# A change to a kernel

A Trainium2 kernel in Tile. Each change is traced through the code before it is run; then its result is given, and at the end why.

## The reference

~~~python
import jax, jax.numpy as jnp
from jax import lax
import numpy as np
D_MODEL = 2048
BATCH = 1
SEQ = 256
DEPTH = 2
CHUNK = 64
N_MIXERS = 2
EPS = 1e-6
GLA_HEADS = 4
GLA_DK = D_MODEL // 2
GLA_DV = D_MODEL
GLA_DK_HEAD = GLA_DK // GLA_HEADS
GLA_DV_HEAD = GLA_DV // GLA_HEADS
GLA_GATE_RANK = 16
GLA_TAU = 16.0
GLA_IN = 2 * GLA_DK + 2 * GLA_DV + GLA_GATE_RANK
SGU_WIDTH = D_MODEL
SGU_BLOCK = 128
SGU_GROUPS = 8
SGU_GROUP_DIM = SGU_WIDTH // SGU_GROUPS
SGU_IN = 3 * SGU_WIDTH
N_GLA_LAYERS = (DEPTH + 1) // 2
N_SGU_LAYERS = DEPTH // 2
kernel_name = "hybrid_gla_sgu_sandwich_trunk"
def rmsnorm(x, gain):
    xf = x.astype(jnp.float32)
    y = xf * lax.rsqrt(jnp.mean(xf * xf, axis=-1, keepdims=True) + EPS)
    return (y * gain.astype(jnp.float32)).astype(x.dtype)
def gla_mixer(h, w_in, w_gate2, b_gate, o_gain, w_out):
    B, S, _ = h.shape
    nc = S // CHUNK
    proj = h @ w_in
    q, k, v, g, glr = jnp.split(
        proj, [GLA_DK, 2 * GLA_DK, 2 * GLA_DK + GLA_DV, 2 * GLA_DK + 2 * GLA_DV], axis=-1)
    log_a = jax.nn.log_sigmoid((glr @ w_gate2 + b_gate).astype(jnp.float32)) / GLA_TAU
    def to_chunks(t, dh):
        return t.astype(jnp.float32).reshape(B, nc, CHUNK, GLA_HEADS, dh).transpose(1, 0, 3, 2, 4)
    qc = to_chunks(q, GLA_DK_HEAD) * (GLA_DK_HEAD ** -0.5)
    kc = to_chunks(k, GLA_DK_HEAD)
    vc = to_chunks(v, GLA_DV_HEAD)
    la = to_chunks(log_a, GLA_DK_HEAD)
    bcum = jnp.cumsum(la, axis=3)
    b_end = bcum[:, :, :, -1:, :]
    k_dec = kc * jnp.exp(b_end - bcum)
    decay = jnp.exp(b_end[:, :, :, 0, :])
    def step(state, xs):
        q_i, k_i, v_i, d_i = xs
        state = state * d_i[..., None] + jnp.einsum('bhck,bhcv->bhkv', k_i, v_i)
        return state, jnp.einsum('bhck,bhkv->bhcv', q_i, state)
    s0 = jnp.zeros((B, GLA_HEADS, GLA_DK_HEAD, GLA_DV_HEAD), jnp.float32)
    _, o = lax.scan(step, s0, (qc, k_dec, vc, decay))
    o = o.transpose(1, 0, 3, 2, 4).reshape(B, S, GLA_HEADS, GLA_DV_HEAD)
    o = o * lax.rsqrt(jnp.mean(o * o, axis=-1, keepdims=True) + EPS)
    o = o.reshape(B, S, GLA_DV) * o_gain.astype(jnp.float32)
    o = o.astype(h.dtype) * jax.nn.silu(g)
    return o @ w_out
def sgu_mixer(h, w_in, ln_gain, ln_bias, w_spatial, b_spatial, w_out):
    B, S, _ = h.shape
    nb = S // SGU_BLOCK
    proj = h @ w_in
    u, v, g = jnp.split(proj, 3, axis=-1)
    u = jax.nn.gelu(u)
    vf = jax.nn.gelu(v).astype(jnp.float32)
    mu = jnp.mean(vf, axis=-1, keepdims=True)
    var = jnp.mean(jnp.square(vf - mu), axis=-1, keepdims=True)
    vn = (vf - mu) * lax.rsqrt(var + EPS) * ln_gain.astype(jnp.float32) + ln_bias.astype(jnp.float32)
    vn = vn.reshape(B, nb, SGU_BLOCK, SGU_GROUPS, SGU_GROUP_DIM)
    pos_chunk = jnp.arange(SGU_BLOCK) // CHUNK
    mask = pos_chunk[:, None] >= pos_chunk[None, :]
    ws = jnp.where(mask[None], w_spatial, 0).astype(jnp.float32)
    vs = jnp.einsum('gij,bnjgd->bnigd', ws, vn) \
        + b_spatial.astype(jnp.float32).T[None, None, :, :, None]
    vs = vs.reshape(B, S, SGU_WIDTH).astype(h.dtype)
    return (u * vs * jax.nn.silu(g)) @ w_out
def setup_inputs(seed: int = 0) -> dict:
    key = jax.random.key(seed)
    ks = jax.random.split(key, 15)
    f32 = jnp.float32
    nrm = lambda k, shape, scale: jax.random.normal(k, shape, f32) * scale
    return {
        "x": nrm(ks[0], (BATCH, SEQ, D_MODEL), 1.0),
        "norm_pre": 1.0 + nrm(ks[1], (DEPTH, D_MODEL), 0.02),
        "norm_post": 1.0 + nrm(ks[2], (DEPTH, D_MODEL), 0.02),
        "gla_w_in": nrm(ks[3], (N_GLA_LAYERS, D_MODEL, GLA_IN), D_MODEL ** -0.5),
        "gla_w_gate2": nrm(ks[4], (N_GLA_LAYERS, GLA_GATE_RANK, GLA_DK), GLA_GATE_RANK ** -0.5),
        "gla_b_gate": nrm(ks[5], (N_GLA_LAYERS, GLA_DK), 0.1),
        "gla_o_gain": 1.0 + nrm(ks[6], (N_GLA_LAYERS, GLA_DV), 0.02),
        "gla_w_out": nrm(ks[7], (N_GLA_LAYERS, GLA_DV, D_MODEL), GLA_DV ** -0.5),
        "sgu_w_in": nrm(ks[8], (N_SGU_LAYERS, D_MODEL, SGU_IN), D_MODEL ** -0.5),
        "sgu_ln_gain": 1.0 + nrm(ks[9], (N_SGU_LAYERS, SGU_WIDTH), 0.02),
        "sgu_ln_bias": nrm(ks[10], (N_SGU_LAYERS, SGU_WIDTH), 0.02),
        "sgu_w_spatial": nrm(ks[11], (N_SGU_LAYERS, SGU_GROUPS, SGU_BLOCK, SGU_BLOCK), SGU_BLOCK ** -0.5),
        "sgu_b_spatial": 1.0 + nrm(ks[12], (N_SGU_LAYERS, SGU_GROUPS, SGU_BLOCK), 0.1),
        "sgu_w_out": nrm(ks[13], (N_SGU_LAYERS, SGU_WIDTH, D_MODEL), SGU_WIDTH ** -0.5),
    }
def reference(x, norm_pre, norm_post, gla_w_in, gla_w_gate2, gla_b_gate, gla_o_gain,
              gla_w_out, sgu_w_in, sgu_ln_gain, sgu_ln_bias, sgu_w_spatial, sgu_b_spatial,
              sgu_w_out):
    for i in range(DEPTH):
        h = rmsnorm(x, norm_pre[i])
        j = i // N_MIXERS
        if i % N_MIXERS == 0:
            y = gla_mixer(h, gla_w_in[j], gla_w_gate2[j], gla_b_gate[j], gla_o_gain[j], gla_w_out[j])
        else:
            y = sgu_mixer(h, sgu_w_in[j], sgu_ln_gain[j], sgu_ln_bias[j], sgu_w_spatial[j],
                          sgu_b_spatial[j], sgu_w_out[j])
        x = x + rmsnorm(y, norm_post[i])
    return x
_drawn_inputs = setup_inputs
def setup_inputs(seed=0):
    import zlib
    import numpy as np
    out = dict(_drawn_inputs(seed))
    spreads = {}
    factors = {}
    for name, (base, spread) in spreads.items():
        noise = np.random.default_rng([zlib.crc32(name.encode()), seed]).standard_normal(out[name].shape)
        drawn = base * np.exp(spread * noise) if base else spread * noise
        out[name] = __import__('jax').numpy.asarray(drawn.astype(out[name].dtype))
    for name, factor in factors.items():
        out[name] = (out[name] * factor).astype(out[name].dtype)
    return out
~~~

## The kernel

This version passes the check below.

~~~python
from contextlib import ExitStack
import concourse.bass as bass
import concourse.tile as tile
from concourse import mybir
from concourse.masks import make_identity
from concourse._compat import with_exitstack
F32 = mybir.dt.float32
F32R = mybir.dt.float32r
BF16 = mybir.dt.bfloat16
AF = mybir.ActivationFunctionType
ALU = mybir.AluOpType
PSUM = bass.MemoryType.PSUM
P = 128
EPS = 1e-6
CHUNK = 64
HEADS = 4
RANK = 16
TAU = 16.0
GROUPS = 8
KC = 2
LAG = 4
AHEAD = 4
WARM = 16
SLOTS = 22
RAWS = 4
SPLITS = 6
@with_exitstack
def trunk(
    ctx: ExitStack,
    tc: tile.TileContext,
    x: bass.AP,
    norm_pre: bass.AP,
    norm_post: bass.AP,
    gla_w_in: bass.AP,
    gla_w_gate2: bass.AP,
    gla_b_gate: bass.AP,
    gla_o_gain: bass.AP,
    gla_w_out: bass.AP,
    sgu_w_in: bass.AP,
    sgu_ln_gain: bass.AP,
    sgu_ln_bias: bass.AP,
    sgu_w_spatial: bass.AP,
    sgu_b_spatial: bass.AP,
    sgu_w_out: bass.AP,
    out: bass.AP,
):
    nc = tc.nc
    D = x.shape[2]
    KT = D // P
    NT = x.shape[1] // P
    DK = D // 2
    NJ = DK // P
    JH = NJ // HEADS
    DV = D // HEADS
    GD = D // GROUPS
    xf = x[0]
    of = out[0]
    C = CHUNK
    S4 = [P, 4, NT * P]
    const = ctx.enter_context(tc.tile_pool(name="const", bufs=1))
    slots = ctx.enter_context(tc.tile_pool(name="slots", bufs=SLOTS))
    wraw = ctx.enter_context(tc.tile_pool(name="wraw", bufs=RAWS))
    wsp = ctx.enter_context(tc.tile_pool(name="wsp", bufs=SPLITS))
    gains = ctx.enter_context(tc.tile_pool(name="gains", bufs=3))
    work = ctx.enter_context(tc.tile_pool(name="work", bufs=5))
    stat = ctx.enter_context(tc.tile_pool(name="stat", bufs=1))
    acc = ctx.enter_context(tc.tile_pool(name="acc", bufs=4, space=PSUM))
    tps = ctx.enter_context(tc.tile_pool(name="tps", bufs=2, space=PSUM))
    aux = ctx.enter_context(tc.tile_pool(name="aux", bufs=2, space=PSUM))
    def small(name, n=1):
        return stat.tile([P, n], F32, name=name, tag=name)
    def slot(shape, dtype, name):
        return slots.tile(shape, dtype, name=name, tag="slot")
    def w512(name, dtype=F32):
        return work.tile([P, 512], dtype, name=name, tag="w512")
    def load(parts, c):
        w = sum(n for _, _, n in parts)
        raw = wraw.tile([P, KC, w], F32, name="raw", tag="raw")
        at = 0
        for src, c0, n in parts:
            nc.sync.dma_start(
                raw[:, :, at : at + n],
                src[c * KC * P : (c + 1) * KC * P, c0 : c0 + n].rearrange("(a p) n -> p a n", p=P),
            )
            at += n
        return raw
    def split(raw):
        shape = [P, KC, raw.shape[2]]
        hi = wsp.tile(shape, F32R, name="whi", tag="whi")
        lo = wsp.tile(shape, F32R, name="wlo", tag="wlo")
        nc.scalar.copy(hi, raw)
        nc.vector.tensor_tensor(lo, raw, hi.bitcast(F32), op=ALU.subtract)
        return hi, lo
    NS = KT // KC
    class Stream:
        def __init__(self, groups, boundaries):
            self.groups = groups
            self.steps = [(g, c) for g in range(len(groups)) for c in range(NS)]
            self.raw, self.split, self.ps, self.live = {}, {}, {}, []
            n = len(self.steps)
            self.order = []
            i = 0
            turns = [b * NS + d for b in boundaries for d in (-LAG, 0) if b * NS + d < n]
            while i < n:
                m = LAG if i in turns else 1
                self.order += [(i + d, t) for t in range(NT) for d in range(m)]
                i += m
        def load(self, i):
            if i < len(self.steps) and i not in self.raw:
                g, c = self.steps[i]
                self.raw[i] = load(self.groups[g]["parts"], c)
        def fetch(self, i):
            if i < len(self.steps) and i not in self.split:
                self.load(i)
                self.split[i] = split(self.raw[i])
        def start(self, gen):
            if gen is not None:
                self.live.append([0, gen])
        def advance(self):
            for e in list(self.live):
                if e[0] > 0:
                    e[0] -= 1
                    continue
                try:
                    e[0] = (next(e[1]) or 1) - 1
                except StopIteration:
                    self.live.remove(e)
        def part(self, i, t):
            g, c = self.steps[i]
            grp = self.groups[g]
            w = sum(n for _, _, n in grp["parts"])
            if c == 0:
                self.ps[g, t] = acc.tile([P, 512], F32, name="acc", tag="acc")
            pt = self.ps[g, t][:, :w]
            ah, al = grp["lhs"]()
            sl = slice(t * P, (t + 1) * P)
            wh, wl = self.split[i]
            for k in range(KC):
                kt = c * KC + k
                xh, xl = ah[kt // 4][:, kt % 4, sl], al[kt // 4][:, kt % 4, sl]
                nc.tensor.matmul(pt, xh, wh[:, k, :], start=kt == 0, stop=False)
                nc.tensor.matmul(pt, xh, wl[:, k, :], start=False, stop=False)
                nc.tensor.matmul(pt, xl, wh[:, k, :], start=False, stop=kt == KT - 1)
            if t == 0 and c == 2 and "pre" in grp:
                self.start(grp["pre"]())
            if c == NS - 1:
                self.start(grp["done"](t, pt))
        def run(self):
            freed, at = 0, 0
            for i, t in self.order:
                self.part(i, t)
                self.advance()
                if t == NT - 1:
                    freed = i + 1
                at = max(at, i)
                for j in range(at + 1, min(at + AHEAD, freed + SPLITS - 1) + 1):
                    self.fetch(j)
            while self.live:
                self.advance()
    def split_T(dst, t, c, tp):
        ah, al = dst
        sl = slice(t * P, (t + 1) * P)
        nc.scalar.copy(ah[c][:, :, sl], tp)
        nc.vector.tensor_tensor(al[c][:, :, sl], tp, ah[c][:, :, sl].bitcast(F32), op=ALU.subtract)
    def transpose4(src):
        tp = tps.tile([P, 4, P], F32, name="tp", tag="tp")
        for k in range(4):
            nc.tensor.transpose(tp[:, k, :], src[:, k * P : (k + 1) * P], ident)
        return tp
    def new_T(name):
        return (
            [slot(S4, F32R, f"{name}h{c}") for c in range(4)],
            [slot(S4, F32R, f"{name}l{c}") for c in range(4)],
        )
    def rstd(sumsq, n, name):
        ms = small(name + "_ms")
        nc.vector.tensor_scalar(ms, sumsq, 1.0 / n, EPS, op0=ALU.mult, op1=ALU.add)
        r = small(name)
        nc.gpsimd.tensor_tensor(r, ms, mhalf, op=ALU.pow)
        return r
    def sumsq(src, dst):
        sq = work.tile([P, 512], BF16, name="sq", tag="sq", bufs=2)
        nc.scalar.activation(sq[:, : src.shape[1]], src, AF.Square, accum_out=dst)
    def row_rstd(src, name):
        ss = small(name + "_ss", 4)
        for c in range(4):
            sumsq(src[:, c * 512 : (c + 1) * 512], ss[:, c : c + 1])
        s1 = small(name + "_s1")
        nc.vector.reduce_sum(s1, ss, axis=mybir.AxisListType.X)
        return rstd(s1, D, name)
    def bcast(vecs, cs):
        g = gains.tile([P, 2, 512], F32, name="gb", tag="gb")
        for i, (v, c) in enumerate(zip(vecs, cs)):
            nc.sync.dma_start(
                g[:, i, :], v[c * 512 : (c + 1) * 512].unsqueeze(0).to_broadcast([P, 512])
            )
        return g
    xs = [const.tile([P, D], F32, name=f"x{t}", tag=f"x{t}") for t in range(NT)]
    vec = const.tile([24, P], F32, name="vec")
    nc.sync.dma_start(vec[0:16], norm_pre[0].rearrange("(a p) -> a p", p=P))
    nc.sync.dma_start(vec[16:24], sgu_b_spatial[0])
    def load_x(c):
        for t in range(NT):
            nc.sync.dma_start(
                xs[t][:, c * 512 : (c + 1) * 512],
                xf[t * P : (t + 1) * P, c * 512 : (c + 1) * 512],
            )
    ident = const.tile([P, P], F32, name="ident")
    make_identity(nc, ident)
    mhalf = const.tile([P, 1], F32, name="mhalf")
    nc.gpsimd.memset(mhalf, -0.5)
    U = const.tile([P, P + 2], F32, name="U")
    nc.gpsimd.memset(U, 0.0)
    for c in range(2):
        r = slice(c * C, (c + 1) * C)
        nc.gpsimd.memset(U[r, r], 1.0 / TAU)
        nc.gpsimd.affine_select(
            out=U[r, r], in_=U[r, r], pattern=[[-1, C]], compare_op=ALU.is_gt,
            fill=0.0, base=0, channel_multiplier=1,
        )
        nc.gpsimd.memset(U[r, P + c : P + c + 1], 1.0 / TAU)
    vecT = const.tile([P, 24], F32, name="vecT")
    gpre0 = vecT[:, 0:16]
    bsp = vecT[:, 16:24]
    hT = new_T("hT")
    def make_hT(c):
        for t in range(NT):
            tp = transpose4(xs[t][:, c * 512 : (c + 1) * 512])
            tmp = w512("ttmp").rearrange("p (a b) -> p a b", b=P)
            nc.vector.tensor_tensor(
                tmp, tp, gpre0[:, c * 4 : c * 4 + 4].unsqueeze(2).to_broadcast([P, 4, P]), op=ALU.mult
            )
            split_T(hT, t, c, tmp)
    W = gla_w_in[0]
    q0, k0, v0, g0, l0 = 0, DK, 2 * DK, 2 * DK + D, 2 * DK + 2 * D
    groups = []
    q, k, la, ek, kd, k2, qT = ([None] * 2 for _ in range(7))
    st = {}
    r0 = [None] * NT
    def q_done(i):
        def f(t, ps):
            if t == 0:
                q[i] = slot([P, NT, 512], F32, f"q{i}")
            if i == 0:
                r0[t] = row_rstd(xs[t], f"r0{t}")
            nc.vector.tensor_scalar(
                q[i][:, t, :], ps, r0[t], float((DK // HEADS) ** -0.5), op0=ALU.mult, op1=ALU.mult
            )
        return f
    for i in range(2):
        groups.append(dict(parts=[(W, q0 + i * 512, 512)], lhs=lambda: hT, done=q_done(i)))
    wg = [None]
    def pre_gate():
        wgr = slot([P, DK], F32, "wgr")
        nc.gpsimd.memset(wgr, 0.0)
        for b in range(4):
            nc.sync.dma_start(wgr[b * 32 : b * 32 + RANK], gla_w_gate2[0])
            nc.sync.dma_start(wgr[b * 32 + RANK : b * 32 + RANK + 1], gla_b_gate)
        wg[0] = slot([P, DK], F32R, "wg")
        yield 8
        nc.scalar.copy(wg[0], wgr)
        for b in (1, 3):
            bs = slice(b * 32, b * 32 + 32)
            nc.vector.tensor_tensor(wg[0][bs], wgr[bs], wg[0][bs].bitcast(F32), op=ALU.subtract)
    groups[1]["pre"] = pre_gate
    G = [const.tile([P, 4, 32], F32, name=f"G{t}", tag=f"G{t}") for t in range(NT)]
    GT = const.tile([P, NT * P], F32R, name="GT")
    for t in range(NT):
        nc.gpsimd.memset(G[t], 0.0)
        nc.gpsimd.memset(G[t][:, 0:2, RANK : RANK + 1], 1.0)
    eS = small("eS", NJ * 4).rearrange("p (j c) -> p j c", c=4)
    dE = small("dE", NJ * 4).rearrange("p (j c) -> p j c", c=4)
    dX = small("dX", NJ * 2).rearrange("p (j c) -> p j c", c=2)
    def gates(t):
        gp = aux.tile([P, 512], F32, name="gp", tag="aux")
        nc.tensor.transpose(gp[:, 0:P], G[t].rearrange("p b n -> p (b n)"), ident)
        nc.vector.tensor_copy(GT[:, t * P : (t + 1) * P], gp[:, 0:P])
        yield 2
        for c in range(2):
            if t == 0:
                la[c] = slot([P, NT, 512], F32, f"la{c}")
                ek[c] = slot(S4, F32, f"ek{c}")
            zp = aux.tile([P, 512], F32, name="zp", tag="aux")
            nc.tensor.matmul(
                zp, GT[:, t * P : (t + 1) * P], wg[0][:, c * 512 : (c + 1) * 512], start=True, stop=True
            )
            za = w512("za")
            nc.scalar.activation(za, zp, AF.Abs)
            nc.scalar.activation(za, za, AF.Exp, scale=-1.0)
            nc.scalar.activation(za, za, AF.Ln, bias=1.0)
            nc.vector.scalar_tensor_tensor(la[c][:, t, :], zp, 0.0, za, op0=ALU.min, op1=ALU.subtract)
        yield 8
        for j0 in range(0, NJ, 2):
            sp = aux.tile([P, 2, P + 2], F32, name="sp", tag="aux")
            for i in range(2):
                j = j0 + i
                nc.tensor.matmul(
                    sp[:, i, :], la[j // 4][:, t, (j % 4) * P : (j % 4 + 1) * P], U, start=True, stop=True
                )
            jl = j0 % 4
            nc.scalar.activation(ek[j0 // 4][:, jl : jl + 2, t * P : (t + 1) * P], sp[:, :, 0:P], AF.Exp)
            nc.vector.tensor_copy(eS[:, j0 : j0 + 2, 2 * t : 2 * t + 2], sp[:, :, P : P + 2])
            yield 1
        nc.scalar.activation(dE[:, :, 2 * t : 2 * t + 2], eS[:, :, 2 * t : 2 * t + 2], AF.Exp)
        if t == 1:
            dS = small("dS", NJ)
            nc.vector.tensor_tensor(dS, eS[:, :, 2], eS[:, :, 3], op=ALU.add)
            nc.vector.tensor_copy(dX[:, :, 0], dE[:, :, 2])
            nc.scalar.activation(dX[:, :, 1], dS, AF.Exp)
    A = [None] * 2
    def keys(t):
        a, b = slice(t * P, t * P + C), slice(t * P + C, (t + 1) * P)
        tt = slice(t * P, (t + 1) * P)
        for c in range(2):
            js = slice(c * 4, c * 4 + 4)
            if t == 0:
                kd[c] = slot(S4, F32, f"kd{c}")
                k2[c] = slot(S4, F32, f"k2{c}")
                qT[c] = slot(S4, F32, f"qT{c}")
                A[c] = [slot([P, 2, 3 * P], F32R, f"A{c}{x}") for x in range(2)]
                for x in range(2):
                    nc.gpsimd.memset(A[c][x].bitcast(F32), 0.0)
            kp = transpose4(k[c][:, t, :])
            nc.vector.tensor_tensor(kd[c][:, :, tt], kp, ek[c][:, :, tt], op=ALU.mult)
            nc.gpsimd.tensor_copy(k2[c][:, :, b], kd[c][:, :, b])
            nc.vector.tensor_tensor(
                k2[c][:, :, a], kd[c][:, :, a],
                dE[:, js, 2 * t + 1 : 2 * t + 2].to_broadcast([P, 4, C]), op=ALU.mult,
            )
            qp = transpose4(q[c][:, t, :])
            nc.scalar.copy(qT[c][:, :, tt], qp)
            yield 1
            if t == 1:
                if c == 0:
                    st["qx"] = slot([P, NJ, P], F32, "qx")
                for e in range(2):
                    es = slice(e * C, (e + 1) * C)
                    nc.vector.tensor_tensor(
                        st["qx"][:, js, es], qT[c][:, :, P + e * C : P + (e + 1) * C],
                        dX[:, js, e : e + 1].to_broadcast([P, 4, C]), op=ALU.mult,
                    )
        if t == 1:
            yield 2
            yield from scores()
    def scores():
        for h in range(HEADS):
            sc = aux.tile([P, 512], F32, name="sc", tag="aux")
            for t in range(NT):
                o = t * P
                for jl in range(JH):
                    j = h * JH + jl
                    c, i = j // 4, j % 4
                    nc.tensor.matmul(
                        sc[0:C, o : o + C], kd[c][:, i, o : o + C], qT[c][:, i, o : o + C],
                        start=jl == 0, stop=jl == JH - 1,
                    )
                for jl in range(JH):
                    j = h * JH + jl
                    c, i = j // 4, j % 4
                    nc.tensor.matmul(
                        sc[:, o + C : o + P], k2[c][:, i, o : o + P], qT[c][:, i, o + C : o + P],
                        start=jl == 0, stop=jl == JH - 1,
                    )
            for jl in range(JH):
                j = h * JH + jl
                nc.tensor.matmul(
                    sc[:, 2 * P : 3 * P], k2[j // 4][:, j % 4, 0:P], st["qx"][:, j, :],
                    start=jl == 0, stop=jl == JH - 1,
                )
            ah, al = (A[h // 2][x][:, h % 2, :] for x in range(2))
            def views(a):
                v = a[:, 0 : 2 * P].rearrange("p (t s) -> p t s", s=P)
                return v[0:C, :, 0:C], v[:, :, C:P], a[:, 2 * P : 3 * P]
            for d, l, s in zip(views(ah), views(al), views(sc)):
                nc.scalar.copy(d, s)
                nc.vector.tensor_tensor(l, s, d.bitcast(F32), op=ALU.subtract)
            yield 1
    kcols = [(0, 336), (336, 344), (680, 344)]
    def k_done(i):
        c0, n = kcols[i]
        def f(t, ps):
            if t == 0 and i == 0:
                k[0] = slot([P, NT, 512], F32, "k0")
            if t == 0 and i == 1:
                k[1] = slot([P, NT, 512], F32, "k1")
            if i == 0:
                gf = small(f"gf{t}", RANK)
                nc.vector.tensor_scalar(gf, ps[:, n:], r0[t], None, op0=ALU.mult)
                ghr = stat.tile([P, RANK], F32R, name=f"ghr{t}", tag=f"ghr{t}")
                nc.vector.tensor_copy(ghr, gf)
                for b in (0, 1):
                    nc.vector.tensor_copy(G[t][:, b, 0:RANK], ghr.bitcast(F32))
                for b in (2, 3):
                    nc.vector.tensor_tensor(G[t][:, b, 0:RANK], gf, ghr.bitcast(F32), op=ALU.subtract)
            for c in range(2):
                a, b = max(c0, c * 512), min(c0 + n, (c + 1) * 512)
                if a < b:
                    nc.vector.tensor_scalar(
                        k[c][:, t, a - c * 512 : b - c * 512], ps[:, a - c0 : b - c0], r0[t], None, op0=ALU.mult
                    )
            yield 3
            if i == 0:
                yield from gates(t)
            if i == 2:
                yield from keys(t)
        return f
    for i, (c0, n) in enumerate(kcols):
        parts = [(W, k0 + c0, n)] + ([(W, l0, RANK)] if i == 0 else [])
        groups.append(dict(parts=parts, lhs=lambda: hT, done=k_done(i)))
    on = [None] * HEADS
    vh, vl = [None] * HEADS, [None] * HEADS
    def v_done(h):
        def f(t, ps):
            if t == 0:
                vh[h] = slot([P, NT, 512], F32R, f"vh{h}")
                vl[h] = slot([P, NT, 512], F32R, f"vl{h}")
                on[h] = slot([P, NT, 512], F32, f"on{h}")
            nc.scalar.activation(vh[h][:, t, :], ps, AF.Copy, scale=r0[t])
            nc.vector.scalar_tensor_tensor(
                vl[h][:, t, :], ps, r0[t], vh[h][:, t, :].bitcast(F32), op0=ALU.mult, op1=ALU.subtract
            )
            yield 4
            op = aux.tile([P, 512], F32, name="op", tag="aux")
            pairs = [(0, 0)] if t == 0 else [(2, 0), (1, 1)]
            ops = []
            for a, s in pairs:
                ah, al = (A[h // 2][x][:, h % 2, a * P : (a + 1) * P] for x in range(2))
                ops += [(ah, vh[h][:, s, :]), (ah, vl[h][:, s, :]), (al, vh[h][:, s, :])]
            for i, (a, b) in enumerate(ops):
                nc.tensor.matmul(op, a, b, start=i == 0, stop=i == len(ops) - 1)
            ss = small(f"oss{h}{t}")
            sumsq(op, ss)
            ro = rstd(ss, DV, f"ro{h}{t}")
            nc.vector.scalar_tensor_tensor(
                on[h][:, t, :], op, ro, st["og"][:, h % 2, :], op0=ALU.mult, op1=ALU.mult
            )
        return f
    def pre_gain(key, vecs, cs):
        def f():
            st[key] = bcast(vecs, cs)
        return f
    for h in range(HEADS):
        grp = dict(parts=[(W, v0 + h * DV, DV)], lhs=lambda: hT, done=v_done(h))
        if h % 2 == 0:
            grp["pre"] = pre_gain("og", [gla_o_gain[0]] * 2, [h, h + 1])
        groups.append(grp)
    def new_T4(key, c, name):
        if key not in st:
            st[key] = ([None] * 4, [None] * 4)
        st[key][0][c] = slot(S4, F32R, f"{name}h{c}")
        st[key][1][c] = slot(S4, F32R, f"{name}l{c}")
    def g_done(h):
        def f(t, ps):
            if t == 0:
                new_T4("ogT", h, "ogT")
            sg = w512("sg")
            nc.scalar.activation(sg, ps, AF.Silu, scale=r0[t])
            nc.vector.tensor_tensor(sg, on[h][:, t, :], sg, op=ALU.mult)
            yield 4
            split_T(st["ogT"], t, h, transpose4(sg))
        return f
    for h in range(HEADS):
        groups.append(dict(parts=[(W, g0 + h * DV, DV)], lhs=lambda: hT, done=g_done(h)))
    def out_groups(key, w_out, gain, name, end):
        yg = [None] * 4
        ss = [small(f"{name}ss{t}", 4) for t in range(NT)]
        def done(c):
            def f(t, ps):
                if t == 0:
                    yg[c] = slot([P, NT, 512], F32, f"{name}g{c}")
                sumsq(ps, ss[t][:, c : c + 1])
                nc.vector.tensor_tensor(yg[c][:, t, :], ps, st[name][:, c % 2, :], op=ALU.mult)
                if c == 3:
                    s1 = small(f"{name}s{t}")
                    nc.vector.reduce_sum(s1, ss[t], axis=mybir.AxisListType.X)
                    yield from end(t, yg, rstd(s1, D, f"{name}r{t}"))
            return f
        gs = [dict(parts=[(w_out, c * 512, 512)], lhs=lambda: st[key], done=done(c)) for c in range(4)]
        for c in (0, 2):
            gs[c]["pre"] = pre_gain(name, [gain] * 2, [c, c + 1])
        return gs
    def add_y(t, c, yg, r):
        cs = slice(c * 512, (c + 1) * 512)
        nc.vector.scalar_tensor_tensor(
            xs[t][:, cs], yg[c][:, t, :], r, xs[t][:, cs], op0=ALU.mult, op1=ALU.add
        )
    r1 = [None] * NT
    def end0(t, yg, r):
        for c in range(4):
            if t == 0:
                new_T4("h2", c, "h2")
            add_y(t, c, yg, r)
            hp = w512("hp")
            eng = nc.vector if c == 0 else nc.gpsimd
            eng.tensor_tensor(
                hp, xs[t][:, c * 512 : (c + 1) * 512], st["gp1", c // 2][:, c % 2, :], op=ALU.mult
            )
            yield 3 if c == 0 else 1
            split_T(st["h2"], t, c, transpose4(hp))
    gs = out_groups("ogT", gla_w_out[0], norm_post[0], "y0", end0)
    def pre_h2():
        for i in range(2):
            st["gp1", i] = bcast([norm_pre[1]] * 2, [2 * i, 2 * i + 1])
    gs[3]["pre"] = pre_h2
    groups += gs
    layer1 = len(groups)
    W2 = sgu_w_in[0]
    vg = [None] * 4
    bst = [small(f"bst{t}", 4 * 6).rearrange("p (c s) -> p c s", s=6) for t in range(NT)]
    wsT = [None] * 2
    def spatial_weights():
        wsr = slot([P, GROUPS, P], F32, "wsr")
        nc.sync.dma_start(wsr, sgu_w_spatial[0].rearrange("g i j -> i g j"))
        for x in range(2):
            wsT[x] = slot([P, GROUPS, P], F32R, f"wsT{x}")
        yield 8
        for c in range(GROUPS // 4):
            gs = slice(c * 4, c * 4 + 4)
            wp = transpose4(wsr[:, gs, :].rearrange("p g j -> p (g j)"))
            nc.scalar.copy(wsT[0][:, gs, :], wp)
            nc.vector.tensor_tensor(wsT[1][:, gs, :], wp, wsT[0][:, gs, :].bitcast(F32), op=ALU.subtract)
            yield 2
        for x in range(2):
            nc.gpsimd.memset(wsT[x][C:P, :, 0:C].bitcast(F32), 0.0)
    def vg_done(c):
        def f(t, ps):
            if t == 0:
                vg[c] = slot([P, NT, 512], F32, f"vg{c}")
            if c == 0:
                r1[t] = row_rstd(xs[t], f"r1{t}")
            nc.scalar.activation(vg[c][:, t, :], ps, AF.Gelu_apprx_tanh, scale=r1[t])
            nc.vector.bn_stats(bst[t][:, c, :], vg[c][:, t, :])
            if c == 3:
                mv = small(f"mv{t}", 2)
                nc.vector.bn_aggr(mv, bst[t].rearrange("p c s -> p (c s)"))
                rv = rstd(mv[:, 1:2], 1.0, f"rv{t}")
                st["ln", t] = mv[:, 0:1], rv
        return f
    for c in range(4):
        groups.append(dict(parts=[(W2, D + c * 512, 512)], lhs=lambda: st["h2"], done=vg_done(c)))
    groups[layer1 + 1]["pre"] = spatial_weights
    u = [None] * 4
    def u_done(c):
        def f(t, ps):
            if t == 0:
                u[c] = slot([P, NT, 512], F32, f"u{c}")
            nc.scalar.activation(u[c][:, t, :], ps, AF.Gelu_apprx_tanh, scale=r1[t])
            a = vg[c][:, t, :]
            mu, rv = st["ln", t]
            nc.vector.tensor_scalar(a, a, mu, rv, op0=ALU.subtract, op1=ALU.mult)
            for i, op in enumerate((ALU.mult, ALU.add)):
                nc.gpsimd.tensor_tensor(a, a, st["lng"][:, i, :], op=op)
        return f
    for c in range(4):
        groups.append(
            dict(
                parts=[(W2, c * 512, 512)], lhs=lambda: st["h2"], done=u_done(c),
                pre=pre_gain("lng", [sgu_ln_gain[0], sgu_ln_bias[0]], [c, c]),
            )
        )
    def sg_done(c):
        def f(t, ps):
            if t == 0:
                new_T4("tT", c, "tT")
            sg = w512("sg2")
            nc.scalar.activation(sg, ps, AF.Silu, scale=r1[t])
            uc = u[c][:, t, :]
            nc.vector.tensor_tensor(uc, uc, sg, op=ALU.mult)
            nh, nl = w512("nh", F32R), w512("nl", F32R)
            nc.scalar.copy(nh, vg[c][:, t, :])
            nc.vector.tensor_tensor(nl, vg[c][:, t, :], nh.bitcast(F32), op=ALU.subtract)
            yield 4
            vp = aux.tile([P, 512], F32, name="vp", tag="aux")
            tt = w512("tt")
            for e in range(2):
                g = 2 * c + e
                es = slice(e * GD, (e + 1) * GD)
                wh, wl = wsT[0][:, g, :], wsT[1][:, g, :]
                nc.tensor.matmul(vp[:, es], wh, nh[:, es], start=True, stop=False)
                nc.tensor.matmul(vp[:, es], wh, nl[:, es], start=False, stop=False)
                nc.tensor.matmul(vp[:, es], wl, nh[:, es], start=False, stop=True)
                nc.vector.scalar_tensor_tensor(
                    tt[:, es], vp[:, es], bsp[:, g : g + 1], uc[:, es], op0=ALU.add, op1=ALU.mult
                )
            yield 3
            split_T(st["tT"], t, c, transpose4(tt))
        return f
    for c in range(4):
        groups.append(dict(parts=[(W2, 2 * D + c * 512, 512)], lhs=lambda: st["h2"], done=sg_done(c)))
    def end1(t, yg, r):
        for c in range(4):
            add_y(t, c, yg, r)
            cs = slice(c * 512, (c + 1) * 512)
            nc.sync.dma_start(of[t * P : (t + 1) * P, cs], xs[t][:, cs])
        return ()
    groups += out_groups("tT", sgu_w_out[0], norm_post[1], "y1", end1)
    s = Stream(groups, [layer1, len(groups)])
    for c in range(4):
        load_x(c)
        s.load(c)
    warm = tps.tile([P, 4, P], F32, name="warm", tag="tp")
    for i in range(WARM):
        nc.tensor.transpose(warm[:, i % 4, :], ident, ident)
    vps = tps.tile([P, 512], F32, name="vps", tag="tp")
    nc.tensor.transpose(vps[:, 0:24], vec, ident[0:24, 0:24])
    nc.vector.tensor_copy(vecT, vps[:, 0:24])
    def hT_rest():
        for c in range(1, 4):
            make_hT(c)
            yield 3
    make_hT(0)
    s.fetch(0)
    s.fetch(1)
    s.start(hT_rest())
    s.run()
_INS = [
    "x", "norm_pre", "norm_post", "gla_w_in", "gla_w_gate2", "gla_b_gate", "gla_o_gain", "gla_w_out",
    "sgu_w_in", "sgu_ln_gain", "sgu_ln_bias", "sgu_w_spatial", "sgu_b_spatial", "sgu_w_out",
]
_OUTS = [((1, 256, 2048), "float32")]
def kernel(**inputs):
    import numpy as _np
    import concourse.bacc as _bacc
    import concourse.tile as _tile
    from concourse import mybir as _mybir
    from concourse.bass_utils import run_bass_kernel_spmd as _run
    nc = _bacc.Bacc("TRN2", target_bir_lowering=False, num_devices=1)
    arrays, args = {}, []
    for name in _INS:
        a = _np.ascontiguousarray(inputs[name])
        arrays[f"in_{name}_dram"] = a
        args.append(nc.dram_tensor(f"in_{name}_dram", a.shape, _mybir.dt.from_np(a.dtype), kind="ExternalInput").ap())
    for i, (shape, dtype) in enumerate(_OUTS):
        dt = _mybir.dt.from_np(_np.dtype(dtype))
        args.append(nc.dram_tensor(f"out_{i}_dram", shape, dt, kind="ExternalOutput").ap())
    with _tile.TileContext(nc) as tc:
        with tc.manual_schedule():
            trunk(tc, *args)
    r = _run(nc, [arrays], core_ids=[0])
    got = tuple(r.results[0][f"out_{i}_dram"] for i in range(len(_OUTS)))
    return got[0]
~~~

## The check

Each version is built for the chip and then run in the instruction-level simulator with its race detector on. The run must end, and the outputs must be finite and agree with the reference within bounds. A version can fail by a data race, a semaphore race, a deadlock, NaN or inf, wrong values, a read of memory that it has not written, or a refusal by the build. The simulator fills memory that was never written with NaN and refuses most reads of bytes that still belong to an earlier tile. Tile gives a tile its slot at its first write; tiles of one tag take their slots in the order in which the code first writes them, while other ready work may be reordered; a deadlock over slots is found when the kernel is built.

## Change 1, to the kernel above

~~~diff
--- before.py
+++ after.py
@@ -21,7 +21,7 @@
 LAG = 4
 AHEAD = 4
 WARM = 16
-SLOTS = 22
+SLOTS = 24
 RAWS = 4
 SPLITS = 6
 @with_exitstack
@@ -271,42 +271,52 @@
     eS = small("eS", NJ * 4).rearrange("p (j c) -> p j c", c=4)
     dE = small("dE", NJ * 4).rearrange("p (j c) -> p j c", c=4)
     dX = small("dX", NJ * 2).rearrange("p (j c) -> p j c", c=2)
-    def gates(t):
-        gp = aux.tile([P, 512], F32, name="gp", tag="aux")
-        nc.tensor.transpose(gp[:, 0:P], G[t].rearrange("p b n -> p (b n)"), ident)
-        nc.vector.tensor_copy(GT[:, t * P : (t + 1) * P], gp[:, 0:P])
-        yield 2
+    def gates():
+        for t in range(NT):
+            gp = aux.tile([P, 512], F32, name="gp", tag="aux")
+            nc.tensor.transpose(gp[:, 0:P], G[t].rearrange("p b n -> p (b n)"), ident)
+            nc.vector.tensor_copy(GT[:, t * P : (t + 1) * P], gp[:, 0:P])
         for c in range(2):
-            if t == 0:
-                la[c] = slot([P, NT, 512], F32, f"la{c}")
-                ek[c] = slot(S4, F32, f"ek{c}")
-            zp = aux.tile([P, 512], F32, name="zp", tag="aux")
-            nc.tensor.matmul(
-                zp, GT[:, t * P : (t + 1) * P], wg[0][:, c * 512 : (c + 1) * 512], start=True, stop=True
-            )
-            za = w512("za")
-            nc.scalar.activation(za, zp, AF.Abs)
-            nc.scalar.activation(za, za, AF.Exp, scale=-1.0)
-            nc.scalar.activation(za, za, AF.Ln, bias=1.0)
-            nc.vector.scalar_tensor_tensor(la[c][:, t, :], zp, 0.0, za, op0=ALU.min, op1=ALU.subtract)
+            la[c] = slot([P, NT, 512], F32, f"la{c}")
+            ek[c] = slot(S4, F32, f"ek{c}")
+        yield 3
+        za = {}
+        for t in range(NT):
+            for c in range(2):
+                zp = aux.tile([P, 512], F32, name="zp", tag="aux")
+                nc.tensor.matmul(
+                    zp, GT[:, t * P : (t + 1) * P], wg[0][:, c * 512 : (c + 1) * 512], start=True, stop=True
+                )
+                za[t, c] = w512("za")
+                nc.scalar.activation(za[t, c], zp, AF.Abs)
+                nc.vector.tensor_scalar(la[c][:, t, :], zp, 0.0, None, op0=ALU.min)
+                yield 1
+        for a in za.values():
+            nc.scalar.activation(a, a, AF.Exp, scale=-1.0)
+        for (t, c), a in za.items():
+            nc.scalar.activation(a, a, AF.Ln, bias=1.0)
+            nc.vector.tensor_tensor(la[c][:, t, :], la[c][:, t, :], a, op=ALU.subtract)
         yield 8
-        for j0 in range(0, NJ, 2):
-            sp = aux.tile([P, 2, P + 2], F32, name="sp", tag="aux")
-            for i in range(2):
-                j = j0 + i
-                nc.tensor.matmul(
-                    sp[:, i, :], la[j // 4][:, t, (j % 4) * P : (j % 4 + 1) * P], U, start=True, stop=True
+        for t in range(NT):
+            for j0 in range(0, NJ, 2):
+                sp = aux.tile([P, 2, P + 2], F32, name="sp", tag="aux")
+                for i in range(2):
+                    j = j0 + i
+                    nc.tensor.matmul(
+                        sp[:, i, :], la[j // 4][:, t, (j % 4) * P : (j % 4 + 1) * P], U,
+                        start=True, stop=True,
+                    )
+                jl = j0 % 4
+                nc.scalar.activation(
+                    ek[j0 // 4][:, jl : jl + 2, t * P : (t + 1) * P], sp[:, :, 0:P], AF.Exp
                 )
-            jl = j0 % 4
-            nc.scalar.activation(ek[j0 // 4][:, jl : jl + 2, t * P : (t + 1) * P], sp[:, :, 0:P], AF.Exp)
-            nc.vector.tensor_copy(eS[:, j0 : j0 + 2, 2 * t : 2 * t + 2], sp[:, :, P : P + 2])
-            yield 1
-        nc.scalar.activation(dE[:, :, 2 * t : 2 * t + 2], eS[:, :, 2 * t : 2 * t + 2], AF.Exp)
-        if t == 1:
-            dS = small("dS", NJ)
-            nc.vector.tensor_tensor(dS, eS[:, :, 2], eS[:, :, 3], op=ALU.add)
-            nc.vector.tensor_copy(dX[:, :, 0], dE[:, :, 2])
-            nc.scalar.activation(dX[:, :, 1], dS, AF.Exp)
+                nc.vector.tensor_copy(eS[:, j0 : j0 + 2, 2 * t : 2 * t + 2], sp[:, :, P : P + 2])
+                yield 1
+        nc.scalar.activation(dE, eS, AF.Exp)
+        dS = small("dS", NJ)
+        nc.vector.tensor_tensor(dS, eS[:, :, 2], eS[:, :, 3], op=ALU.add)
+        nc.vector.tensor_copy(dX[:, :, 0], dE[:, :, 2])
+        nc.scalar.activation(dX[:, :, 1], dS, AF.Exp)
     A = [None] * 2
     def keys(t):
         a, b = slice(t * P, t * P + C), slice(t * P + C, (t + 1) * P)
@@ -327,6 +337,7 @@
                 k2[c][:, :, a], kd[c][:, :, a],
                 dE[:, js, 2 * t + 1 : 2 * t + 2].to_broadcast([P, 4, C]), op=ALU.mult,
             )
+            yield 1
             qp = transpose4(q[c][:, t, :])
             nc.scalar.copy(qT[c][:, :, tt], qp)
             yield 1
@@ -399,8 +410,8 @@
                         k[c][:, t, a - c * 512 : b - c * 512], ps[:, a - c0 : b - c0], r0[t], None, op0=ALU.mult
                     )
             yield 3
-            if i == 0:
-                yield from gates(t)
+            if i == 0 and t == 1:
+                yield from gates()
             if i == 2:
                 yield from keys(t)
         return f
@@ -461,7 +472,7 @@
         return f
     for h in range(HEADS):
         groups.append(dict(parts=[(W, g0 + h * DV, DV)], lhs=lambda: hT, done=g_done(h)))
-    def out_groups(key, w_out, gain, name, end):
+    def out_groups(key, w_out, gain, name, end, extra=None):
         yg = [None] * 4
         ss = [small(f"{name}ss{t}", 4) for t in range(NT)]
         def done(c):
@@ -469,6 +480,8 @@
                 if t == 0:
                     yg[c] = slot([P, NT, 512], F32, f"{name}g{c}")
                 sumsq(ps, ss[t][:, c : c + 1])
+                if extra is not None:
+                    extra(t, c, ps)
                 nc.vector.tensor_tensor(yg[c][:, t, :], ps, st[name][:, c % 2, :], op=ALU.mult)
                 if c == 3:
                     s1 = small(f"{name}s{t}")
@@ -485,23 +498,45 @@
             xs[t][:, cs], yg[c][:, t, :], r, xs[t][:, cs], op0=ALU.mult, op1=ALU.add
         )
     r1 = [None] * NT
+    yp, xp = [None] * 4, [None] * 4
+    def extra0(t, c, ps):
+        gp = st["gp", c // 2][:, c % 2, :]
+        if t == 0:
+            yp[c] = slot([P, NT, 512], F32, f"yp{c}")
+            xp[c] = slot([P, NT, 512], F32, f"xp{c}")
+        nc.vector.tensor_tensor(yp[c][:, t, :], ps, st["gq", c // 2][:, c % 2, :], op=ALU.mult)
+        nc.gpsimd.tensor_tensor(xp[c][:, t, :], xs[t][:, c * 512 : (c + 1) * 512], gp, op=ALU.mult)
     def end0(t, yg, r):
+        hp = {}
+        def add(c):
+            if t == 0:
+                new_T4("h2", c, "h2")
+            hp[c] = w512("hp")
+            nc.vector.scalar_tensor_tensor(
+                hp[c], yp[c][:, t, :], r, xp[c][:, t, :], op0=ALU.mult, op1=ALU.add
+            )
+        add(0)
+        add(1)
         for c in range(4):
-            if t == 0:
-                new_T4("h2", c, "h2")
+            yield 3 if c == 0 else 1
+            split_T(st["h2"], t, c, transpose4(hp[c]))
+            if c < 2:
+                add(c + 2)
+        yield 8
+        for c in range(4):
             add_y(t, c, yg, r)
-            hp = w512("hp")
-            eng = nc.vector if c == 0 else nc.gpsimd
-            eng.tensor_tensor(
-                hp, xs[t][:, c * 512 : (c + 1) * 512], st["gp1", c // 2][:, c % 2, :], op=ALU.mult
-            )
-            yield 3 if c == 0 else 1
-            split_T(st["h2"], t, c, transpose4(hp))
-    gs = out_groups("ogT", gla_w_out[0], norm_post[0], "y0", end0)
-    def pre_h2():
-        for i in range(2):
-            st["gp1", i] = bcast([norm_pre[1]] * 2, [2 * i, 2 * i + 1])
-    gs[3]["pre"] = pre_h2
+            yield 1
+    gs = out_groups("ogT", gla_w_out[0], norm_post[0], "y0", end0, extra0)
+    def pre_y0(i):
+        def f():
+            st["y0"] = bcast([norm_post[0]] * 2, [2 * i, 2 * i + 1])
+            st["gp", i] = bcast([norm_pre[1]] * 2, [2 * i, 2 * i + 1])
+            yield 6
+            st["gq", i] = gains.tile([P, 2, 512], F32, name="gq", tag="gb")
+            nc.gpsimd.tensor_tensor(st["gq", i], st["y0"], st["gp", i], op=ALU.mult)
+        return f
+    for i in range(2):
+        gs[2 * i]["pre"] = pre_y0(i)
     groups += gs
     layer1 = len(groups)
     W2 = sgu_w_in[0]
@@ -569,7 +604,7 @@
             nh, nl = w512("nh", F32R), w512("nl", F32R)
             nc.scalar.copy(nh, vg[c][:, t, :])
             nc.vector.tensor_tensor(nl, vg[c][:, t, :], nh.bitcast(F32), op=ALU.subtract)
-            yield 4
+            yield 6
             vp = aux.tile([P, 512], F32, name="vp", tag="aux")
             tt = w512("tt")
             for e in range(2):
~~~

### Trace

1. The diff, hunk by hunk.
   - `SLOTS` goes from 22 to 24; tag "slot" has 4096-byte buffers.
   - `gates` becomes one generator over both `t`. It touches tag "w512" (four `za`), tag "aux", `la`, `ek`, `eS`, `dE`, `dX`.
   - `keys` gains one `yield 1` before `qp`.
   - `k_done` starts `gates()` only at `t == 1`.
   - `out_groups` gains `extra`.
   - `extra0` writes `yp[c]` and `xp[c]` (tag "slot"). `end0` builds `hp` from them, and `add_y` moves behind `yield 8`. `pre_y0` puts `y0`, `gp`, `gq` in tag "gb" (3 buffers).
   - `sg_done` waits `yield 6` instead of 4.

2. SBUF space, per partition.
   - const: 16384 (x) + 512 + 512 + 32 + 544 (`U`) + 96 + 1024 (`G`) + 1024 (`GT`) = 20128.
   - slots 24 x 4096 = 98304; wraw 16384; wsp 2 x 6 x 4096 = 49152; gains 12288; work 10240 + 2048.
   - stat, padded to 32 bytes per tile, is about 2784.
   - The sum is 211328. The Trainium skill's SBUF page gives about 208 KiB usable, so about 1500 bytes remain. It fits, narrowly.

3. `gates` timing. Call the advance after the first k group's last step for t=0 C0.
   - `k_done(0)` for t=1 starts at C1, so `gates` begins at C4, after both `G` tiles are filled.
   - The `zp` matmuls run at C7 to C10, Exp/Ln at C11, `sp` at C19 to C26, `dE` at C27.
   - `keys(0)` starts at C32 + 3 = C35, so `dE` and `ek` are written in time.
   - Four `za` are live out of five w512 buffers, and no other w512 user runs then. `la` is written by `min(zp, 0)` and then reduced by Ln, the same arithmetic as before.

4. `keys` with the extra yield: does `keys(1)` touch tiles not yet created? Let B0 be k group 2's last t=0 step.
   - `keys(0)` runs c=0 at B3 and B4, c=1 at B5 and B6. `keys(1)` runs c=0 from B4 and c=1 from B6.
   - `kd[1]` and `A[1]` exist from B5, and `qT[1]` is read for `qx` at B8. Scores end at B13, while `v_done(0)` uses `A` only at B20.
   - Slots at `keys(0)`: hT 8, q 2, k 2, ek 2, plus 10 new ones make 24. The old 22 depended on later ready work on `q[0]`, `k[0]` and `ek[0]` running ahead; now all 24 fit.

5. Tag "gb". `og` twice, then `y0`, `gp`, `gq`.
   - The second `og` was last read in `v_done(3)`, long before. `pre_y0(0)` starts at step 2 and writes `gq` six advances later, at step 5; its first reader is step 7.
   - `pre_y0(1)` needs all three buffers. Their last readers are in `done(1)` for t=1, which precedes step 2 of the third out group. No cycle arises.

6. Tag "slot" in the out groups: ogT 8 + yg 4 + yp 4 + xp 4 = 20, then h2 adds 8. ogT chunks 0 and 1 are last read at steps 1 and 3 of the last out group, before h2's first write, so they free slots. All ogT reads precede h2's third chunk. No deadlock shows.

7. Is h2 written before layer 1 reads it? The order around `layer1` has two turns of `LAG = 4`. Number the advances: A0 = last out group's s7 t0, A1 to A4 = s4 to s7 t1. A5 to A8 = layer-1 group 0's s0 to s3 t0, and A9 to A12 = the same for t1. Then A13 s4t0, A14 s4t1, A15 s5t0, A16 s5t1, A17 s6t0, A18 s6t1, A19 s7t0, A20 s7t1.
   - t=0: A0 does `add(0)`, `add(1)`, `yield 3`. Splits c=0..3 come at A3, A4, A5, A6.
   - t=1: it begins at A4; splits come at A7, A8, A9, A10.
   - The t=0 part with s2 (chunk 1) is at A7, after A4; t=1's s0 part precedes advance A9 but follows A7. Every h2 chunk is in place. At most four `hp` are pending out of five buffers.

8. Is `xs` updated before its next reader? After the splits comes `yield 8`, then `add_y(t, c, yg, r)` and `yield 1` per c. `advance` sets the count to 7, skips seven calls and runs on the eighth.
   - t=0: yields at A6, so `add_y` c=0..3 runs at A14, A15, A16, A17.
   - t=1: yields at A10, so `add_y` c=0..3 runs at A18, A19, A20, A21.
   - The reader is `r1[t] = row_rstd(xs[t], f"r1{t}")` in `vg_done(0)`. That function has no yield, so it runs inside `part` at `self.start(grp["done"](t, pt))`, and `run` calls `self.part(i, t)` before `self.advance()`.
   - t=0: read in the s7t0 part, before A19, after A17. Correct.
   - t=1: read in the s7t1 part, before advance A20. Only c=0 and c=1 (A18, A19) have been added. Columns 1024 to 2047 of `xs[1]` still hold the input x.

9. Could dependency tracking repair that? It preserves the traced order: `sumsq` on c=2 and c=3 is traced before `add_y` writes them, so the later write waits for the read. The stale values are read on every schedule, and they are initialised and ordered, so neither a race nor NaN follows.

10. Size of the error. x has mean square near 1, and x plus the normalised y near 2. For rows 128 to 255 the computed mean is about (2 + 1)/2 = 1.5, so `r1[1]` is too large by about sqrt(2/1.5) = 1.15. It scales the arguments of both Gelu calls and of Silu. Later normalisation removes only a common scale, not the changed nonlinear shape, so half the output rows move by percents, while the hi/lo splits elsewhere aim at near-fp32 accuracy.

11. Remaining places. `extra0` has one PSUM input on the vector engine, and gpsimd works on SBUF only. `xp` reads x before any `add_y`, as it should. In `sg_done` the chunk for t=1 is split ten advances after its first product tile, ahead of out step 6. The final output reads `xs` after all `add_y` of layer 0.

12. Weighing: the narrow SBUF sum fits, and slots and gain buffers find releases. The one certain fault is the moved `add_y` for t=1, c=2 and 3, traced after the `row_rstd(xs[1])` that needs it. The forecast is finite output with wrong values in the second row tile.

Verdict before the run: it gives wrong values (chance of passing: 6 in 100).

### Result

The version gave wrong values.

~~~text
output 0 (1, 256, 2048): relative error 2.214e-02 (under 2e-2 is asked for); farthest at (0, 230, 557): 2.4482643604278564 for 2.137935161590576
~~~

## Trying a fix

Step 8 found this fault. The message's farthest point, row 230 of (0, 230, 557), lies in the second row tile, where `row_rstd` reads `xs[1]` two `add_y` calls early. The relative error 2.214e-02 against 2e-2 fits step 10's altered `r1[1]`. A repair can bring forward those writes.

~~~diff
--- before.py
+++ after.py
@@ -523,5 +523,5 @@
             if c < 2:
                 add(c + 2)
-        yield 8
+        yield 5
         for c in range(4):
             add_y(t, c, yg, r)
~~~

With `yield 5` the `add_y` calls run at A11 to A14 for t=0 and A15 to A18 for t=1. Both sets precede their `row_rstd`, in the parts before A19 and A20, and still follow every h2 split, the last at A10. No tile is added, so the space total stays, and the `yg` buffers are released sooner. A second numeric fault hidden under 2.214e-02 is the remaining risk, and looks small. Chance of passing: 94 in 100.

The patched version passed the check.

The pass confirms that with `yield 5` the layer-0 `add_y` calls precede the `row_rstd` of their tile; the patched version was not run on a chip. The patch cures the fault: the statistics now see the whole updated row, and no order beyond that is added. It gives up three of the eight advances of delay, while `add_y` still comes after the h2 splits, as the change intended. No other place needs the same mending.

## Why change 1 failed

The deciding rule comes from Tile's dependency tracking, which keeps the order in which the code traces accesses: a read traced before a write gets the old value. Before the change each `add_y` was traced ahead of its `hp`, so the t=1 calls ended at A9, well before `vg_done(0)` read the tile. A chip would compute the same stale scale (not run).

The trace in hindsight. Step 8 decided it, and steps 9 and 10 hold.

Step 11's "ten advances after its first product tile" is true only if counted from the start of the t=0 generator, one advance earlier. The t=1 generator of `sg_done` splits nine advances after it starts (6 + 3), and three after its `vp` matmuls. The conclusion stands, since out step 6 comes later.

Step 4's "all 24 fit" leaves out `qx`, a 25th tile. It is first written at B6, after the last read of `ek[0]` at B4.

The byte sum of 211328 recounts. The failing version ended with finite values and the patched version passed, so neither met a refusal over space or a deadlock over slots.

To carry over. When a write is delayed by a yield in a generator, count the advances for every row tile, the last one included, against each reader that needs the new value, whether that reader runs at once inside a part or in an `advance` call.
